# A change to a kernel

A Trainium2 kernel in Tile for eight cores. Each change is traced through the code before it is run; then its result is given, and at the end why.

## The inputs

From the reference program:

~~~python
D_MODEL = 1024
BATCH = 1
SEQ = 512
DEPTH = 2
HEAD_DIM = 64
FOX_HEADS = 8
DIFF_HEADS = 4
DIFF_VDIM = 2 * HEAD_DIM
Q_BLOCK = 128
ROPE_THETA = 10000.0
FOX_W = FOX_HEADS * HEAD_DIM
DIFF_QK_W = DIFF_HEADS * 2 * HEAD_DIM
DIFF_V_W = DIFF_HEADS * DIFF_VDIM
ATTN_IN_W = 3 * FOX_W + FOX_HEADS + 2 * DIFF_QK_W + DIFF_V_W
ATTN_CAT_W = FOX_W + DIFF_V_W
SSM_D_INNER = 2 * D_MODEL
SSM_HEAD_DIM = 64
SSM_HEADS = SSM_D_INNER // SSM_HEAD_DIM
SSM_GROUPS = 8
SSM_STATE = 128
SSM_CONV = 4
SSM_CHUNK = 128
SSM_CONV_DIM = SSM_D_INNER + 2 * SSM_GROUPS * SSM_STATE
SSM_IN_W = SSM_D_INNER + SSM_CONV_DIM + SSM_HEADS
D_FF = ((-(-8 * D_MODEL // 3)) + 255) // 256 * 256
NORM_EPS = 1e-6
GATED_NORM_EPS = 1e-5
N_ATTN_LAYERS = (DEPTH + 1) // 2
N_SSM_LAYERS = DEPTH // 2
kernel_name = "fox_diff_mamba2_hybrid_trunk"
_drawn_inputs = setup_float32
def setup_float32(seed: int = 0) -> dict:
    key = jax.random.key(0)
    k = jax.random.split(key, 20)
    nrm = jax.random.normal
    f32 = jnp.float32
    NA, NM = N_ATTN_LAYERS, N_SSM_LAYERS
    dt0 = jnp.exp(jax.random.uniform(k[11], (NM, SSM_HEADS), f32, math.log(1e-3), math.log(1e-1)))
    return {
        "x": nrm(k[0], (BATCH, SEQ, D_MODEL), f32),
        "norm_mix": 1.0 + 0.02 * nrm(k[1], (DEPTH, D_MODEL), f32),
        "norm_ffn": 1.0 + 0.02 * nrm(k[2], (DEPTH, D_MODEL), f32),
        "attn_w_in": nrm(k[3], (NA, D_MODEL, ATTN_IN_W), f32) * D_MODEL ** -0.5,
        "attn_b_forget": jax.random.uniform(k[4], (NA, FOX_HEADS), f32, 1.0, 4.0),
        "attn_w_out": nrm(k[5], (NA, ATTN_CAT_W, D_MODEL), f32) * ATTN_CAT_W ** -0.5,
        "diff_lambda": 0.1 * nrm(k[6], (NA, 4, HEAD_DIM), f32),
        "diff_subln": 1.0 + 0.02 * nrm(k[7], (NA, DIFF_VDIM), f32),
        "ssm_w_in": nrm(k[8], (NM, D_MODEL, SSM_IN_W), f32) * D_MODEL ** -0.5,
        "ssm_conv_w": nrm(k[9], (NM, SSM_CONV, SSM_CONV_DIM), f32) * SSM_CONV ** -0.5,
        "ssm_conv_b": 0.02 * nrm(k[10], (NM, SSM_CONV_DIM), f32),
        "ssm_dt_bias": dt0 + jnp.log(-jnp.expm1(-dt0)),
        "ssm_a_log": jnp.log(jax.random.uniform(k[12], (NM, SSM_HEADS), f32, 1.0, 16.0)),
        "ssm_d": 1.0 + 0.02 * nrm(k[13], (NM, SSM_HEADS), f32),
        "ssm_norm": 1.0 + 0.02 * nrm(k[14], (NM, SSM_D_INNER), f32),
        "ssm_w_out": nrm(k[15], (NM, SSM_D_INNER, D_MODEL), f32) * SSM_D_INNER ** -0.5,
        "ffn_w_gate": nrm(k[16], (DEPTH, D_MODEL, D_FF), f32) * D_MODEL ** -0.5,
        "ffn_w_up": nrm(k[17], (DEPTH, D_MODEL, D_FF), f32) * D_MODEL ** -0.5,
        "ffn_w_down": nrm(k[18], (DEPTH, D_FF, D_MODEL), f32) * D_FF ** -0.5,
        "final_norm": 1.0 + 0.02 * nrm(k[19], (D_MODEL,), f32),
    }
def setup_float32(seed=0):
    import zlib
    import numpy as np
    out = dict(_drawn_inputs(seed))
    spreads = {}
    factors = {'norm_ffn': 2.866,
     'diff_subln': 3.948,
     'ssm_conv_b': 3.219,
     'ssm_d': 6.618,
     'ssm_norm': 4.337,
     'final_norm': 2.839}
    for name, (base, spread) in spreads.items():
        noise = np.random.default_rng([zlib.crc32(name.encode()), seed]).standard_normal(out[name].shape)
        drawn = base * np.exp(spread * noise) if base else spread * noise
        out[name] = __import__('jax').numpy.asarray(drawn.astype(out[name].dtype))
    for name, factor in factors.items():
        out[name] = (out[name] * factor).astype(out[name].dtype)
    return out
def setup_inputs():
    return {k: jnp.asarray(v).astype(jnp.bfloat16) for k, v in setup_float32(0).items()}
~~~

## The kernel

This version passes the check below. Parts that the changes do not touch are left out, as marked.

~~~python
import math
import einops
import ml_dtypes
import numpy as np
import concourse.bass as bass
from concourse import mybir
BF = mybir.dt.bfloat16
F32 = mybir.dt.float32
FR = mybir.dt.float32r
AF = mybir.ActivationFunctionType
OP = mybir.AluOpType
AX = mybir.AxisListType.X
NEG = -1e30
DBG = {}
PRM = {}
class _View:
    def __init__(self, buf, steps, arr):
        self.buf, self.steps, self.arr = buf, steps, arr
    def _n(self, step, arr):
        return _View(self.buf, self.steps + [step], arr)
    def __getitem__(self, idx):
        i2 = idx if isinstance(idx, tuple) else (idx,)
        dummy = tuple(
            i if isinstance(i, (int, slice)) else slice(0, self.arr.shape[n]) for n, i in enumerate(i2)
        )
        arr = self.arr[dummy]
        for n, i in enumerate(i2):
            if not isinstance(i, (int, slice)):
                arr = _Box(self.arr, n, i, dummy).shrink()
        return self._n(lambda a: a[idx], arr)
    def rearrange(self, pat, **kw):
        return self._n(lambda a: a.rearrange(pat, **kw), einops.rearrange(self.arr, pat, **kw))
    def to_broadcast(self, shape):
        return self._n(lambda a: a.to_broadcast(shape), np.broadcast_to(self.arr, shape))
    def bitcast(self, dt):
        return self._n(lambda a: a.bitcast(dt), self.arr)
    def unsqueeze(self, d):
        return self._n(lambda a: a.unsqueeze(d), np.expand_dims(self.arr, d))
    @property
    def shape(self):
        return self.arr.shape
    def real(self):
        a = self.buf.tile()
        for s in self.steps:
            a = s(a)
        return a
    def box(self):
        lo, hi = int(self.arr.min()), int(self.arr.max())
        w = self.buf.width
        bits = np.zeros(w, np.uint8)
        bits[(self.arr[0] % w).ravel()] = 1
        return lo // w, hi // w, int.from_bytes(np.packbits(bits).tobytes(), "big")
class _Box:
    def __init__(self, arr, n, i, dummy):
        self.arr, self.n, self.i, self.dummy = arr, n, i, dummy
    def shrink(self):
        size = self.i.size if hasattr(self.i, "size") else 128
        d = list(self.dummy)
        d[self.n] = slice(0, size)
        return self.arr[tuple(d)]
class _Buf:
    def __init__(self, shape, dt, make, tag=None, ready=0.0, over=(), dyn=False):
        self.shape, self.dt, self.make, self.tag = list(shape), dt, make, tag
        self.width = int(np.prod(shape[1:]))
        self.arr = np.arange(int(np.prod(shape)), dtype=np.int32).reshape(shape)
        self._tile = None
        self.acc = []
        self.over = over
        self.psum = False
        self.users = []
        self.freed = None
    def tile(self):
        if self._tile is None:
            self._tile = self.make()
        return self._tile
    def __getitem__(self, idx):
        return _View(self, [], self.arr)[idx]
class _Op:
    __slots__ = ("eng", "calls", "dur", "lat", "deps", "succ", "prio", "start", "end", "idx", "bufs", "table", "bytes", "bonus", "inst", "fill", "cols")
class _Rec:
    def __init__(self):
        self.ops = []
        self.last_pe = None
        self.bonus = 0.0
        self.chain = []
        self.depth = 2
        self.join = False
    def add(self, eng, call, reads, writes, dur, lat, table=None, merge=None, nbytes=0):
        op = merge
        if op is None:
            op = _Op()
            op.eng, op.calls, op.dur, op.lat, op.deps, op.succ = eng, [], 0.0, lat, {}, []
            op.cols = 0
            op.idx, op.bufs, op.table, op.bytes, op.bonus, op.inst = len(self.ops), [], table, 0, self.bonus, None
            self.ops.append(op)
        op.calls.append(call)
        op.dur += dur
        op.bytes += nbytes
        for v, wr in [(r, False) for r in reads] + [(w, True) for w in writes]:
            b = v.buf
            box = v.box()
            if not b.acc:
                for o in b.over:
                    for a, _, _ in o.acc:
                        if a is not op:
                            op.deps[a.idx] = a
            for a, aw, ab in b.acc:
                if (wr or aw) and a is not op:
                    if box[0] <= ab[1] and ab[0] <= box[1] and box[2] & ab[2]:
                        op.deps[a.idx] = a
            b.acc.append((op, wr, box))
            if b not in op.bufs:
                op.bufs.append(b)
                b.users.append(op)
        return op
    def schedule(self, caps):
        ops = self.ops
        for op in ops:
            for a in op.deps.values():
                a.succ.append(op)
        for op in reversed(ops):
            op.prio = op.dur + op.lat + max((s.prio for s in op.succ), default=0.0)
        left = {op.idx: len(op.deps) for op in ops}
        avail = {}
        for op in ops:
            avail.setdefault(op.eng, [])
        for op in ops:
            if left[op.idx] == 0:
                avail[op.eng].append(op)
        free = dict.fromkeys(avail, 0.0)
        free["PE"] = 0.6
        slots = {t: [0.0] * n for t, n in caps.items()}
        holders = {}
        remaining = {}
        dma_free = 0.0
        table = None
        cols = {}
        sp_ends = []
        FILL, FILL_MIN = PRM.get("fill", 0.75), PRM.get("fmin", 0.2)
        def clock(t):
            k = int((t + 8.5) / 3.4133)
            if cols.get(k - 1, 0.0) < 3450:
                return 1.2
            return 2.4 if cols.get(k - 2, 0.0) < 3450 else 1.95
        order = []
        done = 0
        while done < len(ops):
            best = None
            for e, lst in avail.items():
                cand = []
                for op in lst:
                    t = free[e]
                    for a in op.deps.values():
                        t = max(t, a.end)
                    ok = True
                    need = {}
                    for b in op.bufs:
                        if b.tag is not None and b not in holders:
                            need[b.tag] = need.get(b.tag, 0) + 1
                    for tg, n in need.items():
                        fr = sorted(slots[tg])
# ... lines 162 to 170 left out
                if e in ("SP",):
                    t, op = min(cand, key=lambda c: c[1].idx)
                else:
                    t, op = max((c for c in cand if c[0] <= t0 + PRM.get("tol", 0.12)), key=lambda c: c[1].prio + c[1].bonus)
                if best is None or t < best[0]:
                    best = (t, e, op)
            assert best is not None, "no op can run: " + str({t: len(s) for t, s in slots.items()})
            t, e, op = best
            if e == "SP":
                if len(sp_ends) >= 8:
                    t = max(t, sp_ends[-8])
            avail[e].remove(op)
            op.start = t
            dur = op.dur
            if e == "ACT" and op.table is not None:
                if table not in op.table:
                    dur += 1.3
                    table = op.table[0]
            if e == "PE":
                gap = t - free["PE"] - 0.1
                nf = 0
                if gap > FILL_MIN:
                    nf = max(0, int(gap * (0.9 if t < 4.0 else FILL) / (256e-3 / clock(t - gap))))
                op.fill = nf
                tk = int((t - gap * 0.5 + 8.5) / 3.4133)
                cols[tk] = cols.get(tk, 0.0) + 256.0 * nf
                left_us, cur = op.dur * 1.95, t
                while left_us > 1e-9:
                    tk = int((cur + 8.5) / 3.4133)
                    room = (tk + 1) * 3.4133 - 8.5 - cur + 1e-6
                    done_us = min(left_us, room * clock(cur))
                    cols[tk] = cols.get(tk, 0.0) + done_us / (op.dur * 1.95) * op.cols
                    cur += done_us / clock(cur)
                    left_us -= done_us
                dur = cur - t
            free[e] = t + dur
            if op.bytes:
                s = max(t + (1.25 if e == "SP" else 0.25), dma_free)
                dma_free = s + op.bytes / 358e3
                op.end = dma_free + op.lat
                if e == "SP":
                    sp_ends.append(op.end)
            else:
                op.end = t + dur + op.lat
            for b in op.bufs:
                if b.tag is not None:
# ... lines 217 to 223 left out
                    if remaining[b] == 0:
                        slots[b.tag].append(max(u.end for u in b.users))
            order.append(op)
            done += 1
            for s in op.succ:
                left[s.idx] -= 1
                if left[s.idx] == 0:
                    avail[s.eng].append(s)
        order.sort(key=lambda o: o.start)
        self.est = max(o.end for o in ops)
        return order
def _real(x):
    return x.real() if isinstance(x, _View) else x
class _Eng:
    def __init__(self, rec, name, eng):
        self.rec, self.name, self.eng = rec, name, eng
    def __getattr__(self, meth):
        def f(*args, **kw):
            vs = [a for a in args if isinstance(a, _View)] + [a for a in kw.values() if isinstance(a, _View)]
            if "out" in kw:
                outs = [kw["out"]] if isinstance(kw["out"], _View) else []
            else:
                outs = [args[0]] if isinstance(args[0], _View) else []
            if kw.get("accum_out") is not None:
                outs.append(kw["accum_out"])
            ids = {id(o) for o in outs}
            reads = [v for v in vs if id(v) not in ids]
            fn = getattr(self.eng, meth)
            gate = None
            if self.name == "SP" and self.rec.chain:
                gate = self.rec.chain[max(0, len(self.rec.chain) - self.rec.depth)]
            def call():
                i = fn(*[_real(a) for a in args], **{k: _real(v) for k, v in kw.items()})
                op.inst = i
                if gate is not None:
                    self.rec.tc.add_manual_dep(
                        i.ins, gate.inst.ins.name,
                        mybir.DependencyInfo(mybir.DependencyClass.Sync, mybir.DependencyReason.DATA),
                        reason="load order",
                    )
            dur, lat, table, merge, nb = self.cost(meth, args, kw, outs, reads)
            op = self.rec.add(self.name, call, reads, outs, dur, lat, table, merge, nb)
            if gate is not None:
                op.deps[gate.idx] = gate
                if nb > 100000:
                    self.rec.chain.append(op)
            if self.name == "PE":
                op.cols += int(np.prod(outs[0].shape[1:]))
                self.rec.last_pe = (op, outs[0])
            return op
        return f
    def cost(self, meth, args, kw, outs, reads):
        o = outs[0] if outs else reads[0]
        n = int(np.prod(o.shape[1:])) if len(o.shape) > 1 else 1
        psum = any(v.buf.psum for v in outs + reads)
        f32 = any(v.buf.dt == F32 for v in outs + reads)
        if self.name == "PE":
            dur = max(n / 1.95, 30.0) / 1e3
            if meth in ("matmul", "transpose") and reads[0].buf.dt == F32:
                dur *= 4
            if meth == "matmul" and reads[0].buf.dt == FR:
                dur *= 2
            merge = None
            if (kw.get("start") is False or self.rec.join) and self.rec.last_pe is not None and not getattr(self.rec, "brk", False):
                lo, lv = self.rec.last_pe
                if lv.buf is o.buf and lo.idx == len(self.rec.ops) - 1:
                    merge = lo
            self.rec.brk = False
            return dur, 0.22, None, merge, 0
        if self.name == "DVE":
            k = 1 / 0.96
            if meth in ("tensor_tensor",) and not f32 and not psum:
                k /= 2
            elif meth in ("tensor_copy", "tensor_scalar", "memset") and not f32 and not psum:
                k /= 4
            if meth in ("reduce_sum",):
                n = int(np.prod(reads[0].shape[1:]))
            base = 0.13 if meth in ("tensor_scalar", "scalar_tensor_tensor") and n > 64 else 0.07
            if meth == "tensor_scalar" and psum:
                return 0.07 + n * 0.78e-3, 0.13, None, None, 0
            return base + n * k / 1e3, 0.13, None, None, 0
        if self.name == "ACT":
            fn = kw.get("func")
            table = None
            if fn == AF.Exp:
                table = (0, 6)
            elif fn == AF.Tanh:
                table = (0,)
            elif fn == AF.Ln:
                table = (6,)
            if fn == AF.Ln:
                return 1.4, 0.13, None, None, 0
            if fn == AF.Exp and outs[0].buf.nm == "scrap":
                return 1.4, 0.13, None, self.rec.ops[-1], 0
            dur = 0.06 + n / 1200 + (0.0 if any(v.buf.psum for v in reads) else 0.03)
            if kw.get("accum_out") is not None:
                dur += 0.15
            return dur, 0.145, table, None, 0
        if self.name == "POOL":
            if kw.get("op") == OP.pow:
                return 0.36 + 0.15 * n, 0.12, None, None, 0
            if meth == "memset":
                return 0.04 + n / 1280, 0.12, None, None, 0
            return 0.1 + n / 450, 0.12, None, None, 0
        if self.name == "SP":
            rows = 128 if not outs else o.shape[0]
            nb = n * rows * (4 if o.buf.dt == F32 else 2)
            run = o.shape[-1] * (4 if o.buf.dt == F32 else 2)
            if run < 512:
                nb = max(2 * nb, n * rows // o.shape[-1] * 158)
# ... lines 334 to 373 left out
def kernel(tc, ins, outs):
    nc = tc.nc
    rec = _Rec()
    rec.tc = tc
    V, S, G = _Eng(rec, "DVE", nc.vector), _Eng(rec, "ACT", nc.scalar), _Eng(rec, "POOL", nc.gpsimd)
    T, D = _Eng(rec, "PE", nc.tensor), _Eng(rec, "SP", nc.sync)
# ... lines 380 to 389 left out
    ) as sb_, tc.sbuf_pool(name="ep", bufs=1) as ep, tc.psum_pool(name="ps", bufs=1) as pp_:
        class Pool:
            def __init__(self, pool, rot, psum=False):
                self.pool, self.rot, self.psum = pool, rot, psum
            def tile(self, shape, dt, name, tag=None, bufs=None):
                tag = tag or name
                if self.rot:
                    bufs = bufs or 2
                    caps[tag] = max(caps.get(tag, 0), bufs)
                    b = _Buf(
                        shape, dt, lambda: self.pool.tile(list(shape), dt, name=name, tag=tag, bufs=caps[tag]), tag=tag
                    )
                else:
                    b = _Buf(shape, dt, lambda: self.pool.tile(list(shape), dt, name=name, tag=name, bufs=1))
                b.psum = self.psum
                b.nm = name
                return b
        wp, gp, sb, pp = Pool(wp_, False), Pool(gp_, False), Pool(sb_, True), Pool(pp_, True, True)
        eoff = {}
        ebufs = []
        def place(key, shape, dt, name, over):
            n = 1
            for d in shape[1:]:
                n *= d
            n = -(-n * (2 if dt == BF else 4) // 32) * 32
            o = eoff.get(key, 0)
            eoff[key] = o + n
            b = _Buf(shape, dt, lambda: ep.tile(list(shape), dt, name=name, offset=o), over=over)
            b.nm = name
            return b
        def early(shape, dt, name):
            b = place("e", shape, dt, name, ())
            ebufs.append(b)
            return b
        def late(shape, dt, name):
            return place("l", shape, dt, name, ebufs)
        def pmm(shape=(128, 512), dt=F32):
            return pp.tile(list(shape), dt, tag="mm", name="mm", bufs=3)
        def paux(shape=(128, 512), dt=F32):
            return pp.tile(list(shape), dt, tag="aux", name="aux", bufs=4)
        halfs = wp.tile([128, 256], BF, name="halfs")
        V.memset(halfs[:], 0.5)
        consts = wp.tile([128, 6, 128], BF, name="consts")
        ident, upper, negtri, perm, ones, negup = (consts[:, i, :] for i in range(6))
        identf = wp.tile([128, 128], FR, name="identf")
        ident32 = wp.tile([128, 128], F32, name="ident32")
        v1a = wp.tile([8, 128], BF, name="v1a")
        v1 = wp.tile([16, 128], BF, name="v1")
# ... lines 438 to 454 left out
        dmask = wp.tile([128, 512], BF, name="dmask")
# ... lines 456 to 458 left out
        bf_c = wp.tile([128, 1], BF, name="bf_c")
# ... lines 460 to 462 left out
        lamb = wp.tile([128, 256], BF, name="lamb")
# ... lines 464 to 467 left out
        v1s = wp.tile([1, 128], BF, name="v1s")
# ... lines 469 to 471 left out
        g_row = wp.tile([128, 128], BF, name="g_row")
# ... lines 473 to 483 left out
        w_ao_f = wp.tile([128, 4, 128], BF, name="w_ao_f")
        w_ao_d = wp.tile([128, 4, 128], BF, name="w_ao_d")
# ... lines 486 to 490 left out
        def tload(out, in_):
            tiny.append((out, in_))
        def some(n):
            for _ in range(min(n, len(tiny))):
                o, i = tiny.pop(0)
                D.dma_start(out=o, in_=i)
        v2 = wp.tile([24, 128], BF, name="v2")
# ... lines 498 to 509 left out
        sv = wp.tile([128, 3, 4], BF, name="sv")
# ... lines 511 to 515 left out
        def load_ffn(i):
            al = late if i else (lambda sh, dt, name: wp.tile(sh, dt, name=name))
# ... lines 518 to 524 left out
            def load_d(gate=None):
                if gate is not None:
                    rec.chain = [gate]
                wd = ins["ffn_w_down"][i].rearrange("(r q) f -> r q f", r=8)
                for a, n in ((0, 8), (8, 8), (16, 6)):
                    D.dma_start(
                        out=d[:, a:a + n, :].rearrange("q a f -> q (a f)"),
                        in_=wd[:, 16 * a:16 * (a + n), :].rearrange("r (p a) f -> r p (a f)", p=16),
                    )
# ... lines 534 to 538 left out
        w_s = wp.tile([128, 8, 772], BF, name="w_s")
        wsi = ins["ssm_w_in"][0].rearrange("(k p) f -> p k f", p=128)
        L8 = {}
        def ssm_loads(gate):
            rec.chain = [gate]
            D.dma_start(out=w_s[:, :, 0:256], in_=wsi[:, :, bass.ds(pid * 256 + 2048, 256)])
            D.dma_start(out=w_s[:, :, 256:384], in_=wsi[:, :, bass.ds(pid * 128 + 4096, 128)])
            D.dma_start(out=w_s[:, :, 384:512], in_=wsi[:, :, bass.ds(pid * 128 + 5120, 128)])
            D.dma_start(out=w_s[:, :, 512:768], in_=wsi[:, :, bass.ds(pid * 256, 256)])
            D.dma_start(out=w_s[:, :, 768:772], in_=wsi[:, :, bass.ds(pid * 4 + 6144, 4)])
        def late_loads():
            L8["ut"] = late([128, 4, 515], BF, name="ut")
            G.memset(L8["ut"][:, :, 0:3], 0.0)
            L8["w_so"] = late([128, 16, 128], BF, name="w_so")
        def out_loads(gate):
            rec.chain = [gate]
            D.dma_start(out=L8["w_so"][:], in_=ins["ssm_w_out"][0].rearrange("(k p) f -> p k f", p=128))
            load_ffn(1)()
        rec.bonus = PRM.get("prep", 12.0)
        V.tensor_copy(identf[:], ident)
        G.tensor_copy(out=ident32[:], in_=ident)
        nhalf = wp.tile([128, 16], F32, name="nhalf")
        scrap = wp.tile([128, 1], F32, name="scrap")
        G.memset(nhalf[:], -0.5)
        vc1 = wp.tile([128, 16], F32, name="vc1")
        t = paux((128, 512), BF)
        T.transpose(t[:, 0:1], v1s[:], ident[0:1, 0:1])
        V.tensor_copy(vc1[:, 0:1], t[:, 0:1])
        ta = paux((128, 512), BF)
        T.transpose(ta[:, 0:8], v1a[:], ident[0:8, 0:8])
        vca = wp.tile([128, 8], F32, name="vca")
        V.tensor_copy(vca[:], ta[:, 0:8])
# ... lines 571 to 573 left out
        subln8 = wp.tile([128, 1], F32, name="subln8")
# ... lines 575 to 577 left out
        lp = wp.tile([128, 2, 64], F32, name="lp")
        lv = lamb[:].rearrange("p (a b c) -> p a b c", a=2, b=2)
        V.tensor_tensor(out=lp[:], in0=lv[:, :, 0, :], in1=lv[:, :, 1, :], op=OP.mult)
        ls = wp.tile([128, 4], F32, name="ls")
        V.reduce_sum(ls[:, 0:2], lp[:], axis=AX)
        S.activation(out=ls[:, 2:4], in_=ls[:, 0:2], func=AF.Exp)
        nlam = wp.tile([128, 1], F32, name="nlam")
        V.tensor_tensor(out=nlam[:], in0=ls[:, 3:4], in1=ls[:, 2:3], op=OP.subtract)
        V.tensor_scalar(out=nlam[:], in0=nlam[:], scalar1=-lam_init, scalar2=None, op0=OP.add)
        bfc = wp.tile([128, 1], F32, name="bfc")
        V.tensor_copy(bfc[:], bf_c[:])
        def late_vectors():
            t = paux((128, 512), BF)
            T.transpose(t[:, 0:5], v1[0:5, :], ident[0:5, 0:5])
            V.tensor_copy(vc1[:, 8:13], t[:, 0:5])
        sel = wp.tile([64, 4], BF, name="sel")
        rowhl = [wp.tile([64, 2, 128], BF, name=f"rowhl{h}") for h in range(2)]
        vc2 = wp.tile([128, 24], F32, name="vc2")
        L8["dg"] = late([128, 20, 128], BF, name="dg")
        svf = wp.tile([128, 3, 4], F32, name="svf")
        nA = wp.tile([128, 4], F32, name="nA")
        dcol = wp.tile([128, 2], F32, name="dcol")
        dgd = late([128, 2, 128], BF, name="dgd")
        def ssm_prep():
            for h in range(2):
                G.memset(rowhl[h][:], 0.0)
            V.tensor_tensor(out=sel[:], in0=ident[0:64, 0:4], in1=ident[0:64, 4:8], op=OP.add)
            V.tensor_tensor(out=sel[:], in0=sel[:], in1=ident[0:64, 32:36], op=OP.add)
            t = paux((128, 512), BF)
            T.transpose(t[:, 0:20], v2[0:20, :], ident[0:20, 0:20])
# ... lines 608 to 613 left out
            V.tensor_copy(svf[:], sv[:])
            S.activation(out=nA[:], in_=svf[:, 1, :], func=AF.Exp)
            V.tensor_scalar(out=nA[:], in0=nA[:], scalar1=-1.0, scalar2=None, op0=OP.mult)
            for j in range(2):
# ... lines 618 to 620 left out
        YD = [gp.tile([128, 8, 128], BF, name=f"yd{h}") for h in range(2)]
        XG = [[gp.tile([128, 8, 256], BF, name=f"xg{s}{h}") for h in range(2)] for s in range(2)]
        XG.append(XG[0])
        ST = [[gp.tile([128, 8, 2], F32, name=f"st{s}{h}") for h in range(2)] for s in range(3)]
        HF = [[gp.tile([128, 8, 256], BF, name=f"hf{h}{m}") for m in range(3)] for h in range(2)]
        YS = [[gp.tile([128, 2, 8, 128], BF, name=f"ys{h}{m}") for m in range(2)] for h in range(2)]
        YF = [YS[h][0][:].rearrange("p q r f -> p (q r f)")[:, 0:1024].rearrange("p (a f) -> p a f", a=4) for h in range(2)]
        XF = [
            [XG[1][h][:].rearrange("p a b -> p (a b)").rearrange("p (j r f) -> p j r f", j=2, r=8)[:, j] for j in range(2)]
            for h in range(2)
        ]
        ST3 = [[gp.tile([128, 8, 1], F32, name=f"sf{h}{j}") for j in range(2)] for h in range(2)]
        shared = [*YD, *sum(XG[:2], []), *sum(ST, []), *sum(ST3, []), *sum(HF, []), *sum(YS, [])]
        xres = wp.tile([128, 512], F32, name="xres")
        nsem = 2 * (2 + 3 + 3 + 6 + 2 + 4)
        live = {}
        SPREAD = "R (p a) f -> S (R p) a f"
        def gather(dst, src, pat="R p f -> S p R f"):
            def call():
                cc = live["cc"]
                sem = live["sems"].pop(0)
                d, s_ = dst.real(), src.real()
                sizes = {"p": 16} if "(R p)" in pat else None
                inc = cc.remote_dma_broadcast_einops(d, s_, remote_sem=sem, repeat=pat, sizes=sizes)
                cc.wait_inc(sem, inc, acquire=[d])
            n = int(np.prod(dst.shape)) * (4 if dst.buf.dt == F32 else 2)
            rec.add("POOL", call, [src], [dst], 0.06, 0.6, nbytes=n)
        def bcast_row(rt, want05):
            p = paux((128, 256))
# ... lines 650 to 654 left out
            rb = sb.tile([128, 256], F32, name="rb")
            S.activation(out=rb[:], in_=p[:], func=AF.Copy)
            rb05 = None
            if want05:
                rb05 = sb.tile([128, 256], F32, name="rb05")
                S.activation(out=rb05[:], in_=p[:], func=AF.Copy, scale=0.5)
            return rb, rb05
        def pow_rstd(dst, src, n, scale, eps):
            w = src.shape[-1]
            ms = sb.tile([128, 4], F32, name="ms")
            V.tensor_scalar(out=ms[:, 0:n], in0=src, scalar1=scale, scalar2=eps, op0=OP.mult, op1=OP.add)
            G.tensor_tensor(out=dst, in0=ms[:, 0:n], in1=nhalf[:, 0:n], op=OP.pow)
        def norm_in(st, want05=True):
            tot = sb.tile([128, 2], F32, name="tot")
            V.reduce_sum(tot[:], st[:].rearrange("p r j -> p j r"), axis=AX)
            rt = sb.tile([128, 2], FR, name="rt")
            G.tensor_tensor(out=rt[:], in0=tot[:], in1=nhalf[:, 0:2], op=OP.pow)
            rb, rb05 = bcast_row(rt, want05)
            return rt, rb, rb05
        def pre_x(h, g):
            xrg = sb.tile([128, 256], F32, name="xrg")
            S.activation(out=xrg[:], in_=xres[:, h * 256:(h + 1) * 256], func=AF.Copy, scale=g)
            return xrg
        def send_x(s, h, g, xrg, upd):
            xr = xres[:, h * 256:(h + 1) * 256]
            xs = sb.tile([128, 256], BF, name="xs")
            V.scalar_tensor_tensor(out=xs[:], in0=upd, scalar=g, in1=xrg[:], op0=OP.mult, op1=OP.add)
            gather(XG[s][h][:], xs[:])
            V.tensor_tensor(out=xr, in0=upd, in1=xr, op=OP.add)
            sq = sb.tile([128, 256], BF, name="sq")
            S.activation(out=sq[:], in_=xr, func=AF.Square)
            p = paux((128, 2))
            for j in range(2):
                T.matmul(p[:, j:j + 1], sq[:, j * 128:(j + 1) * 128], ones[:, 0:1], start=True, stop=True)
            st = sb.tile([128, 2], F32, name="stl")
            V.tensor_scalar(
                out=st[:], in0=p[:], scalar1=1.0 / 1024, scalar2=1e-6 / 8, op0=OP.mult, op1=OP.add
            )
            gather(ST[s][h][:], st[:])
        def ln1p(e):
            S.activation(out=e[:], in_=e[:], func=AF.Ln, bias=1.0)
            S.activation(out=scrap[:], in_=nhalf[:, 0:1], func=AF.Exp)
        xg0 = early([128, 8, 512], BF, name="xg0")
        ss = wp.tile([128, 4], F32, name="ss")
        rt0 = wp.tile([128, 4], FR, name="rt0")
        junk = early([128, 1024], BF, name="junk")
        def xin_half(h):
            for j in range(2):
                b = 2 * h + j
                S.activation(out=junk[:], in_=xt[:, b, :], func=AF.Square, accum_out=ss[:, b:b + 1])
            pow_rstd(rt0[:, 2 * h:2 * h + 2], ss[:, 2 * h:2 * h + 2], 2, 1.0 / 1024, 1e-6)
            for kk in range(4):
# ... lines 707 to 711 left out
                for k2 in range(2):
# ... lines 713 to 718 left out
                    else:
                        S.activation(
                            out=xg0[:, k, h * 256:(h + 1) * 256], in_=p[:, k2, :], func=AF.Copy, scale=g0[k]
                        )
        fqT = wp.tile([64, 512], BF, name="fqT")
        fkT = wp.tile([64, 512], BF, name="fkT")
        dkT = wp.tile([128, 512], BF, name="dkT")
        dqT = wp.tile([128, 2, 128], BF, name="dqT")
        vt = wp.tile([128, 4, 192], BF, name="vt")
        lfh = wp.tile([128, 4], BF, name="lfh")
        lfl = wp.tile([128, 4], BF, name="lfl")
        nb = wp.tile([128, 512], F32, name="nb")
        nbm = wp.tile([128, 512], F32, name="nbm")
        ff = wp.tile([128, 4], F32, name="ff")
        def rope(dst, praw, rbs, cos, sin, n):
            raw = sb.tile([128, 256], BF, name="rraw")
            V.tensor_tensor(out=raw[:, 0:n], in0=praw, in1=rbs, op=OP.mult)
            p = paux((128, 256))
            T.matmul(p[:, 0:n], perm, raw[:, 0:n], start=True, stop=True)
            a = sb.tile([128, 256], F32, name="ra", bufs=1)
            b = sb.tile([128, 256], F32, name="rbb", bufs=1)
            G.tensor_tensor(out=a[:, 0:n], in0=raw[:, 0:n], in1=cos, op=OP.mult)
            V.tensor_tensor(out=b[:, 0:n], in0=p[:, 0:n], in1=sin, op=OP.mult)
            V.tensor_tensor(out=dst, in0=a[:, 0:n], in1=b[:, 0:n], op=OP.add)
        def attn_proj(h):
            c0 = h * 256
# ... lines 745 to 747 left out
            for j in range(2):
# ... lines 749 to 753 left out
                    )
                V.tensor_scalar(
                    out=ff[:, b:b + 1], in0=p[:, j:j + 1], scalar1=rt[:, j:j + 1].bitcast(F32), scalar2=bfc[:],
                    op0=OP.mult, op1=OP.add,
                )
            z = ff[:, 2 * h:2 * h + 2]
            e = sb.tile([128, 2], F32, name="lse")
            S.activation(out=e[:], in_=z, func=AF.Abs)
            S.activation(out=e[:], in_=e[:], func=AF.Exp, scale=-1.0)
            ln1p(e)
            lf = sb.tile([128, 2], F32, name="lf")
            V.scalar_tensor_tensor(out=lf[:], in0=z, scalar=0.0, in1=e[:], op0=OP.min, op1=OP.subtract)
            V.tensor_copy(lfh[:, 2 * h:2 * h + 2], lf[:])
            V.tensor_tensor(out=lfl[:, 2 * h:2 * h + 2], in0=lf[:], in1=lfh[:, 2 * h:2 * h + 2], op=OP.subtract)
            p = paux((128, 256))
            mm = []
            for b in range(2 * h, 2 * h + 2):
                for l in (lfh, lfl):
                    lb = l[:, b:b + 1].to_broadcast([128, 128])
# ... lines 773 to 780 left out
            if h:
                S.activation(
                    out=nb[:, c0:c0 + 256], in_=p[:], func=AF.Identity, scale=-8.0, bias=nb[:, c0 - 1:c0]
                )
            else:
                S.activation(out=nb[:, c0:c0 + 256], in_=p[:], func=AF.Copy, scale=-8.0)
            for q in range(2):
                s0 = c0 + q * 128
                V.tensor_tensor(out=nbm[:, s0:s0 + 128], in0=nb[:, s0:s0 + 128], in1=negtri, op=OP.add)
            p = pmm()
            for k in range(8):
# ... lines 792 to 807 left out
        def attn_val(h):
            rt = rt0[:, 2 * h:2 * h + 2]
            for j in range(2):
                b = 2 * h + j
                p = pmm()
                for k in range(8):
                    T.matmul(
                        p[:, 0:192], xg0[:, k, b * 128:(b + 1) * 128], w_at[:, k, 384:576],
                        start=k == 0, stop=k == 7,
                    )
                S.activation(out=vt[:, b, :], in_=p[:, 0:192], func=AF.Copy, scale=rt[:, j:j + 1].bitcast(F32))
        def softmax_part(ps, adds, W, stage):
            sc = sb.tile([128, 512], F32, name="sc", tag="sc", bufs=3)
            nm = sb.tile([128, 2], F32, name="nm", bufs=4)
            if len(adds) == 1:
                a, lo, hi = adds[0]
                V.tensor_tensor_reduce(
                    out=sc[:, lo:hi], in0=ps[:, lo:hi], in1=a, scale=-0.125, scalar=3e38,
                    op0=OP.add, op1=OP.min, accum_out=nm[:, 0:1],
                )
            else:
                for i, (a, lo, hi) in enumerate(adds):
                    V.tensor_tensor_reduce(
                        out=sc[:, lo:hi], in0=ps[:, lo:hi], in1=a, scale=-0.125, scalar=3e38,
                        op0=OP.add, op1=OP.min, accum_out=nm[:, i:i + 1],
                    )
                V.tensor_tensor(out=nm[:, 0:1], in0=nm[:, 0:1], in1=nm[:, 1:2], op=OP.min)
            pr = sb.tile([128, 512], BF, name="pr", bufs=3)
            rs = sb.tile([128, 1], F32, name="rs", bufs=4)
            S.activation(
                out=pr[:, 0:W], in_=sc[:, 0:W], func=AF.Exp, scale=-1.0, bias=nm[:, 0:1], accum_out=rs[:]
            )
            r = sb.tile([128, 1], F32, name="rr", bufs=4)
            V.reciprocal(r[:], rs[:])
            return pr, r
        yd_s = [sb.tile([128, 128], BF, name=f"yds{h}", bufs=1) for h in range(2)]
        yf_s = [sb.tile([64, 256], BF, name=f"yfs{h}", bufs=1) for h in range(2)]
        def attn_core(h):
            W = 256 * (h + 1)
            prs = []
            for c in range(2):
# ... lines 849 to 853 left out
                dgm = sb.tile([128, 128], BF, name="dgm", bufs=4)
# ... lines 855 to 869 left out
            wT = sb.tile([128, 512], BF, name="wT", bufs=3)
# ... lines 871 to 876 left out
            ob = sb.tile([128, 128], BF, name="ob")
            so = sb.tile([128, 2], F32, name="so")
            S.activation(out=ob[:], in_=po[:], func=AF.Square, accum_out=so[:, 0:1])
            ob2 = sb.tile([128, 128], BF, name="ob2")
            V.tensor_copy(ob2[:], po[:])
            pow_rstd(so[:, 1:2], so[:, 0:1], 1, 1.0 / 128, 1e-6)
            dgm = sb.tile([128, 128], BF, name="dgm", bufs=4)
# ... lines 884 to 888 left out
            for j in range(2):
                qb = 2 * h + j
                W = (qb + 1) * 128
# ... lines 892 to 897 left out
                dgm = sb.tile([128, 128], BF, name="dgm", bufs=4)
# ... lines 899 to 905 left out
                wT = sb.tile([128, 512], BF, name="wT", bufs=3)
# ... lines 907 to 914 left out
        def xres_init():
            p = paux((128, 512), BF)
            for b in range(4):
                T.transpose(p[:, b * 128:(b + 1) * 128], xo[:, b, :], ident)
            V.tensor_copy(xres[:], p[:])
# ... lines 920 to 935 left out
        def ffn_up(i, s, h):
# ... lines 937 to 940 left out
            for m, (a, n) in enumerate(((0, 128), (128, 128), (256, 96))):
# ... lines 942 to 948 left out
                gn = sb.tile([128, 256], BF, name="gn")
                V.tensor_tensor(out=gn[0:n, :], in0=pg[0:n, 0:256], in1=rb05[0:n, :], op=OP.mult)
                th = sb.tile([128, 256], BF, name="th")
                S.activation(out=th[0:n, :], in_=gn[0:n, :], func=AF.Tanh)
                sg = sb.tile([128, 256], BF, name="sg")
                V.scalar_tensor_tensor(
                    out=sg[0:n, :], in0=th[0:n, :], scalar=1.0, in1=gn[0:n, :], op0=OP.add, op1=OP.mult
                )
                y = sb.tile([128, 256], BF, name="yy", bufs=4)
                V.tensor_tensor(out=y[0:n, :], in0=pu[0:n, 0:256], in1=sg[0:n, :], op=OP.mult)
                gather(HF[h][m][:, 0:n // 16, :], y[0:n, :], SPREAD)
        def ffn_down(h):
            xrg = pre_x(h, g_mix1)
            p = pmm()
            for m, n in enumerate((8, 8, 6)):
                rec.brk = True
                for a in range(n):
                    T.matmul(
                        p[:, 0:256], w_d[0][:, 8 * m + a, :], HF[h][m][:, a, :],
                        start=m == 0 and a == 0, stop=m == 2 and a == 5,
                    )
            tmp = sb.tile([128, 256], F32, name="dtmp")
            V.tensor_tensor(out=tmp[:], in0=p[:, 0:256], in1=rbs[(0, h)][:], op=OP.mult)
            send_x(1, h, g_mix1, xrg, tmp[:])
        def ffn_down_fin(h):
# ... lines 974 to 977 left out
            xT = sb.tile([128, 2, 128], F32, name="xT")
            S.activation(out=xT[:], in_=pT[:], func=AF.Copy)
            for j in range(2):
                p = pmm()
                for m, n in enumerate((8, 8, 6)):
                    rec.brk = True
                    for a in range(n):
                        T.matmul(
                            p[:, 0:128], HF[h][m][:, a, j * 128:(j + 1) * 128], w_d[1][:, 8 * m + a, :],
                            start=m == 0 and a == 0, stop=m == 2 and a == 5,
                        )
                xn = sb.tile([128, 128], F32, name="xn")
                V.scalar_tensor_tensor(
                    out=xn[:], in0=p[:, 0:128], scalar=rts[(1, h)][:, j:j + 1].bitcast(F32), in1=xT[:, j, :],
                    op0=OP.mult, op1=OP.add,
                )
                sq = sb.tile([128, 128], F32, name="sqf")
                st = sb.tile([128, 2], F32, name="stl")
                V.tensor_tensor_reduce(
                    out=sq[:], in0=xn[:], in1=xn[:], scale=1.0 / 1024, scalar=1e-6 / 8, op0=OP.mult, op1=OP.add,
                    accum_out=st[:, 0:1],
                )
                gather(ST3[h][j][:], st[:, 0:1])
                xs = sb.tile([128, 128], BF, name="xsf")
# ... lines 1002 to 1005 left out
        def ssm_half(h):
# ... lines 1007 to 1018 left out
            if h == 0:
                out_loads(rec.last_pe[0])
            dz = sb.tile([128, 2, 4], F32, name="dz")
            for j in range(2):
                V.scalar_tensor_tensor(
                    out=dz[:, j, :], in0=pd[:, j, :], scalar=rt[:, j:j + 1].bitcast(F32), in1=svf[:, 0, :],
                    op0=OP.mult, op1=OP.add,
                )
            e = sb.tile([128, 2, 4], F32, name="dte")
            S.activation(out=e[:], in_=dz[:], func=AF.Abs)
            S.activation(out=e[:], in_=e[:], func=AF.Exp, scale=-1.0)
            ln1p(e)
            dt = sb.tile([128, 2, 4], F32, name="dt")
            V.scalar_tensor_tensor(out=dt[:], in0=dz[:], scalar=0.0, in1=e[:], op0=OP.max, op1=OP.add)
            adt = sb.tile([128, 2, 4], F32, name="adt")
            V.tensor_tensor(out=adt[:], in0=dt[:], in1=nA[:].unsqueeze(1).to_broadcast([128, 2, 4]), op=OP.mult)
            ahl = sb.tile([128, 2, 2, 4], BF, name="ahl")
            V.tensor_copy(ahl[:, :, 0, :], adt[:])
            V.tensor_tensor(out=ahl[:, :, 1, :], in0=adt[:], in1=ahl[:, :, 0, :], op=OP.subtract)
            pr = paux((8, 2, 128))
            for j in range(2):
# ... lines 1040 to 1051 left out
            nacs = sb.tile([128, 2, 4], F32, name="nacs")
            V.tensor_scalar(out=nacs[:], in0=pc[:], scalar1=-1.0, scalar2=None, op0=OP.mult)
            sil = sb.tile([128, 4, 256], BF, name="sil")
            for q in range(4):
# ... lines 1056 to 1068 left out
                th = sb.tile([128, 256], BF, name="th")
                S.activation(out=th[:], in_=p2[:, 0:256], func=AF.Tanh)
                V.scalar_tensor_tensor(
                    out=sil[:, q, :], in0=th[:], scalar=1.0, in1=p2[:, 0:256], op0=OP.add, op1=OP.mult
                )
            szs = sb.tile([128, 2, 256], BF, name="szs")
            for q in range(2):
# ... lines 1076 to 1080 left out
                zl = sb.tile([128, 256], BF, name="gn")
                V.tensor_tensor(out=zl[:], in0=p[:, 0:256], in1=rb[:], op=OP.mult)
                th = sb.tile([128, 256], BF, name="th")
                S.activation(out=th[:], in_=zl[:], func=AF.Tanh, scale=0.5)
                V.scalar_tensor_tensor(
                    out=szs[:, q, :], in0=th[:], scalar=1.0, in1=zl[:], op0=OP.add, op1=OP.mult
                )
            gt = sb.tile([128, 2, 256], BF, name="gt")
            for j in range(2):
                c = 2 * h + j
                tk = slice(j * 128, (j + 1) * 128)
                BT, CT = sil[:, 2, tk], sil[:, 3, tk]
                pa = paux((128, 4, 128))
                if c:
# ... lines 1095 to 1102 left out
                    E = sb.tile([128, 4, 128], BF, name="E")
                    S.activation(out=E[:], in_=pe[:], func=AF.Exp)
                    eend = sb.tile([128, 4], F32, name="eend")
                    S.activation(out=eend[:], in_=pe[:, :, 127], func=AF.Exp)
                T.matmul(
                    pa[:], ident, negup.unsqueeze(1).to_broadcast([128, 4, 128]), start=True, stop=False
# ... lines 1109 to 1114 left out
                L = sb.tile([128, 4, 128], BF, name="L")
# ... lines 1116 to 1120 left out
                X = sb.tile([128, 4, 64], BF, name="X")
# ... lines 1122 to 1125 left out
                Bt = sb.tile([128, 128], BF, name="Bt")
                S.activation(out=Bt[:], in_=pt[:, 2, :], func=AF.Copy)
                Xd = sb.tile([128, 4, 64], BF, name="Xd")
# ... lines 1129 to 1133 left out
                cbm = sb.tile([128, 128], BF, name="cbm")
                V.tensor_copy(cbm[:], pcb[:])
                Gm = sb.tile([128, 4, 128], BF, name="Gm")
# ... lines 1137 to 1139 left out
                CE = None
                if c:
                    CE = sb.tile([128, 4, 128], BF, name="CE")
# ... lines 1143 to 1146 left out
                for q in range(2):
                    T.matmul(py[:, q, :], dgd[:, q, :], sil[:, q, tk], start=True, stop=False)
                    rec.join = True
                    for hh in range(2):
                        o = py[hh * 64:hh * 64 + 64, q, :]
                        H = 2 * q + hh
# ... lines 1153 to 1170 left out
                sq = sb.tile([128, 2, 128], BF, name="gsq")
# ... lines 1172 to 1175 left out
                rg = sb.tile([128, 1], FR, name="rg")
# ... lines 1177 to 1179 left out
                yo = sb.tile([128, 2, 128], BF, name="yo")
# ... lines 1181 to 1185 left out
        def ssm_out(h):
            xrg = pre_x(h, g_ffn[1])
            p = pmm()
            for j in range(2):
                rec.brk = True
                for r in range(8):
                    for q in range(2):
                        T.matmul(
                            p[:, j * 128:(j + 1) * 128], L8["w_so"][:, 2 * r + q, :], YS[h][j][:, q, r, :],
                            start=r == 0 and q == 0, stop=r == 7 and q == 1,
                        )
            send_x(2, h, g_ffn[1], xrg, p[:, 0:256])
        def fin_out(h):
            for j in range(2):
                tot = sb.tile([128, 1], F32, name="totf")
                V.reduce_sum(tot[:], ST3[h][j][:].rearrange("p r j -> p j r"), axis=AX)
                rt = sb.tile([128, 1], F32, name="rtf")
                G.tensor_tensor(out=rt[:], in0=tot[:], in1=nhalf[:, 0:1], op=OP.pow)
                b = 2 * h + j
                o = YS[h][j][:].rearrange("p q r f -> p (q r f)")[:, 0:1024]
                src = XF[h][j].rearrange("p r f -> p (r f)")
                V.tensor_scalar(out=o, in0=src, scalar1=rt[:], scalar2=None, op0=OP.mult)
                D.dma_start(out=outs[0][0][b * 128:(b + 1) * 128, :], in_=o)
# ... lines 1209 to 1226 left out
        for si, (late_half, fn, arg) in enumerate(stages):
# ... lines 1228 to 1230 left out
        wps = pp.tile([128, 512], F32, tag="warm", name="warm", bufs=1)
        def fill(n):
            for _ in range(n):
                nc.tensor.matmul(
                    wps.tile()[:, 0:256], halfs.tile()[:, 0:128], halfs.tile()[:], start=True, stop=True
                )
# ... lines 1237 to 1243 left out
        E = mybir.EngineType
        real = [t.tile() for t in shared]
# ... lines 1246 to 1252 left out
~~~

## The check

Each version is built for the chip and then run in the instruction-level simulator with its race detector on. The run must end, and the outputs must be finite and agree with the reference within bounds. A version can fail by a data race, a semaphore race, a deadlock, NaN or inf, wrong values, a read of memory that it has not written, or a refusal by the build. The simulator fills memory that was never written with NaN and refuses most reads of bytes that still belong to an earlier tile. Tile gives a tile its slot at its first write; tiles of one tag take their slots in the order in which the code first writes them, while other ready work may be reordered; a deadlock over slots is found when the kernel is built. The race detector takes semaphore waits and drains, with what follows from them, as order. Queue order serves between TensorE's matmuls and transposes, except in the row-tile case below; on another engine it does not order a compute instruction's write after an earlier compute instruction's read, whatever the distance. It also counts as data races, when nothing orders them, two engines on one PSUM bank and 32-partition quadrant, reads included; two matmuls from different row tiles of one tiling mode into one bank and quadrant; and two Pool instructions in which different Q7 cores both read or both write the same 16 partitions, the cores being counted from each operand's start partition. A wait on an engine's compute instruction covers its earlier compute instructions. Most reads of SBUF or PSUM bytes last written under another tensor's name are refused, padding included.

## Change 1, to the kernel above

~~~diff
--- before.py
+++ after.py
@@ -76,7 +76,7 @@
     def __getitem__(self, idx):
         return _View(self, [], self.arr)[idx]
 class _Op:
-    __slots__ = ("eng", "calls", "dur", "lat", "deps", "succ", "prio", "start", "end", "idx", "bufs", "table", "bytes", "bonus", "inst", "fill", "cols")
+    __slots__ = ("eng", "calls", "dur", "lat", "deps", "succ", "prio", "start", "end", "idx", "bufs", "table", "bytes", "bonus", "inst", "fill", "cols", "pre")
 class _Rec:
     def __init__(self):
         self.ops = []
@@ -90,7 +90,7 @@
         if op is None:
             op = _Op()
             op.eng, op.calls, op.dur, op.lat, op.deps, op.succ = eng, [], 0.0, lat, {}, []
-            op.cols = 0
+            op.cols, op.pre = 0, 0.0
             op.idx, op.bufs, op.table, op.bytes, op.bonus, op.inst = len(self.ops), [], table, 0, self.bonus, None
             self.ops.append(op)
         op.calls.append(call)
@@ -133,7 +133,7 @@
         holders = {}
         remaining = {}
         dma_free = 0.0
-        table = None
+        table = 6
         cols = {}
         sp_ends = []
         FILL, FILL_MIN = PRM.get("fill", 0.75), PRM.get("fmin", 0.2)
@@ -149,7 +149,7 @@
             for e, lst in avail.items():
                 cand = []
                 for op in lst:
-                    t = free[e]
+                    t = free[e] + op.pre
                     for a in op.deps.values():
                         t = max(t, a.end)
                     ok = True
@@ -180,6 +180,7 @@
                 if len(sp_ends) >= 8:
                     t = max(t, sp_ends[-8])
             avail[e].remove(op)
+            t -= op.pre
             op.start = t
             dur = op.dur
             if e == "ACT" and op.table is not None:
@@ -311,10 +312,6 @@
                 table = (0,)
             elif fn == AF.Ln:
                 table = (6,)
-            if fn == AF.Ln:
-                return 1.4, 0.13, None, None, 0
-            if fn == AF.Exp and outs[0].buf.nm == "scrap":
-                return 1.4, 0.13, None, self.rec.ops[-1], 0
             dur = 0.06 + n / 1200 + (0.0 if any(v.buf.psum for v in reads) else 0.03)
             if kw.get("accum_out") is not None:
                 dur += 0.15
@@ -558,7 +555,6 @@
         V.tensor_copy(identf[:], ident)
         G.tensor_copy(out=ident32[:], in_=ident)
         nhalf = wp.tile([128, 16], F32, name="nhalf")
-        scrap = wp.tile([128, 1], F32, name="scrap")
         G.memset(nhalf[:], -0.5)
         vc1 = wp.tile([128, 16], F32, name="vc1")
         t = paux((128, 512), BF)
@@ -634,6 +630,9 @@
         xres = wp.tile([128, 512], F32, name="xres")
         nsem = 2 * (2 + 3 + 3 + 6 + 2 + 4)
         live = {}
+        rec.add(
+            "ACT", lambda: nc.scalar.preload_act_table_set("natural_log_exp_and_others"), [], [], 1.28, 0.0
+        ).bonus = 1e3
         SPREAD = "R (p a) f -> S (R p) a f"
         def gather(dst, src, pat="R p f -> S p R f"):
             def call():
@@ -691,9 +690,16 @@
                 out=st[:], in0=p[:], scalar1=1.0 / 1024, scalar2=1e-6 / 8, op0=OP.mult, op1=OP.add
             )
             gather(ST[s][h][:], st[:])
-        def ln1p(e):
-            S.activation(out=e[:], in_=e[:], func=AF.Ln, bias=1.0)
-            S.activation(out=scrap[:], in_=nhalf[:, 0:1], func=AF.Exp)
+        def ln1p_exp_abs(e, z):
+            def call():
+                er, zr = e.real(), z.real()
+                nc.scalar.preload_act_table_set("natural_log_exp_and_others")
+                nc.scalar.activation(out=er, in_=zr, func=AF.Abs)
+                nc.scalar.activation(out=er, in_=er, func=AF.Exp, scale=-1.0)
+                nc.scalar.activation(out=er, in_=er, func=AF.Ln, bias=1.0)
+                nc.scalar.preload_act_table_set("exp_and_others")
+            op = rec.add("ACT", call, [z], [e], 1.28 + 0.6 + 1.28, 0.145 - 1.28, (0,))
+            op.pre = 1.28
         xg0 = early([128, 8, 512], BF, name="xg0")
         ss = wp.tile([128, 4], F32, name="ss")
         rt0 = wp.tile([128, 4], FR, name="rt0")
@@ -760,7 +766,7 @@
             e = sb.tile([128, 2], F32, name="lse")
             S.activation(out=e[:], in_=z, func=AF.Abs)
             S.activation(out=e[:], in_=e[:], func=AF.Exp, scale=-1.0)
-            ln1p(e)
+            S.activation(out=e[:], in_=e[:], func=AF.Ln, bias=1.0)
             lf = sb.tile([128, 2], F32, name="lf")
             V.scalar_tensor_tensor(out=lf[:], in0=z, scalar=0.0, in1=e[:], op0=OP.min, op1=OP.subtract)
             V.tensor_copy(lfh[:, 2 * h:2 * h + 2], lf[:])
@@ -1025,9 +1031,7 @@
                     op0=OP.mult, op1=OP.add,
                 )
             e = sb.tile([128, 2, 4], F32, name="dte")
-            S.activation(out=e[:], in_=dz[:], func=AF.Abs)
-            S.activation(out=e[:], in_=e[:], func=AF.Exp, scale=-1.0)
-            ln1p(e)
+            ln1p_exp_abs(e[:], dz[:])
             dt = sb.tile([128, 2, 4], F32, name="dt")
             V.scalar_tensor_tensor(out=dt[:], in0=dz[:], scalar=0.0, in1=e[:], op0=OP.max, op1=OP.add)
             adt = sb.tile([128, 2, 4], F32, name="adt")
~~~

### Trace

1. The diff, hunk by hunk.
   - `_Op.__slots__` gains `pre`, and `add` sets `op.cols, op.pre = 0, 0.0`.
   - `schedule` starts with `table = 6`. A candidate's time becomes `free[e] + op.pre`, and after the pick `t -= op.pre` runs before `op.start = t`.
   - `cost` loses its special Ln and scrap branches.
   - The `scrap` tile [128,1] F32 goes.
   - A `rec.add("ACT", ...)` with no operands loads `natural_log_exp_and_others`, with bonus 1e3.
   - `ln1p` is replaced by `ln1p_exp_abs(e, z)`: one op holding preload, Abs, Exp, Ln and preload, with `pre` = 1.28.
   - `attn_proj` now issues Ln directly on `lse`.
   - `ssm_half` calls `ln1p_exp_abs(e[:], dz[:])` on tags `dte` and `dz`, shape [128,2,4] F32.

2. Slots and `pre`. Every op is created in `add`, so `op.pre` always exists. A merged op keeps its first value. This closes at `op.cols, op.pre = 0, 0.0`.

3. The operand-free op. Does `add` tolerate empty lists? The loop over reads and writes runs zero times, `deps` is `{}` and `bufs` is `[]`. `left` is 0, so it enters `avail["ACT"]` at once. `add` returns the op, so `.bonus = 1e3` is legal. Its `inst` stays None, but gates are taken from `rec.chain`. The printed chains are set by `rec.chain = [gate]`, with gates such as `rec.last_pe[0]`, and grow only by large SP loads. No printed line reads `inst` of this op. Lines 162-170 and 217-223 are left out. The preload call's exact signature is not printed, and the Trainium skill does not say how it is spelled.

4. Activation tables. Is any function run under a set that lacks it? The Trainium skill's ScalarE page puts both exp and ln in `natural_log_exp_and_others`, tanh in `exp_and_others`, and cheap functions such as abs in every set. It also states that a load is normally put before each activation that needs one. The combined op runs Exp and Ln under the first set, then preloads the set that holds Exp and Tanh. In `attn_proj`, Abs, Exp and Ln all fit the first set. The values stay log(1+exp(-|z|)), as before. Closed for the numbers.

5. `scrap`. The printed uses were the tile, the merge test in `cost`, and the body of `ln1p`; all three are removed. Both `ln1p(e)` calls are replaced. The merged Exp carried no data anyone reads, and no wait depended on its result. Nothing is left dangling in the printed lines.

6. The in-place chain on `e`. Abs writes `er` from `zr`, then Exp and Ln update `er`, all on ScalarE through tile views, so the tracked RAW dependencies put waits between them. Operands are fp32 in SBUF, and bias 1.0 and scale -1.0 are as before. `e.real()` and `z.real()` obtain the tiles when the call runs. `dz` and `dte` have two slots each by `bufs = bufs or 2` and two halves, so slot pressure does not arise.

7. Emission order. Does the new start time keep a producer ahead of its reader? Previously `t >= a.end` for each dependency and `op.start = t`, so `order.sort(key=lambda o: o.start)` placed every producer first. Now the pick has `t = max(free + 1.28, a.end)`, and the stored start is `t - 1.28 = max(free, a.end - 1.28)`.

8. Numbers for the producer. `dz[:, j, :]` is written by DVE `scalar_tensor_tensor` with n = 4. Its base is 0.07 because n > 64 is false, so duration is 0.07 + 4/960 = 0.074 and latency 0.13. Hence `a.end = a.start + 0.204`.
   - ACT free since 50.0, second `dz` write starting at 52.0: `a.end` = 52.204, t = max(51.28, 52.204) = 52.204, start = 50.924. The combined op sorts ahead of both `dz` writes (the j = 0 write starts near 51.9).
   - ACT free at 51.5: t = 52.78, start = 51.5, still before 52.0.
   - ACT free at 52.3: t = 53.58, start = 52.3, after the writes.
   So the order holds only if ScalarE's previous op ends no earlier than the last `dz` write starts.

9. Does another line repair that? `left` reaching zero only makes the op a candidate; it does not bound its start. The sort comes after, with no dependency in its key. The dictionary `op.deps` is not consulted after picking in the printed part. The emission loop is in left-out lines 1237-1252, but the calls are one closure: the preload cannot be emitted early without the Abs that reads `zr`.

10. Does ScalarE stay busy there? `dz` needs `rt` and the `pd` matmuls. `rt` comes from `reduce_sum` and a GpSimd pow, modelled at 0.36 + 0.15*2 = 0.66 plus latency. The `rb` copy needs a broadcast matmul after `rt`, so it is later than `rt`. The Tanh ops on `p2` need convolution work first. The visible ACT work beforehand includes the other half's `pre_x` and Square, about 0.3 each. An idle ScalarE when `dz` is written is therefore likely in at least one half. If `rb` becomes a candidate first with t below free + 1.28, it is taken and pushes `free` past the writes, which would save that half. Lines 1007-1018 are left out, so this is likely rather than certain.

11. Consequence. With the closure emitted first, Abs reads a `dz` tile that no earlier instruction wrote. The tracker takes program order, so it sees a read followed later by the writes, a WAR and not a RAW. No wait for the data exists. Each half has its own `dz` tile, so the bytes are unwritten or from another tile.

12. Weighing. Tables, the removed tile and the operand-free op close. The finding is the back-dated start: step 9 finds no printed line that restores order, and step 10 makes the condition likely but dependent on the schedule. The expected first symptom is a read of the never-written `dz`. If ScalarE is busy at both `dz` writes, the version passes.

Verdict before the run: it reads memory that it has not written, or goes out of bounds (chance of passing: 42 in 100).

### Result

The version read memory that it had not written, or went out of bounds.

~~~text
concourse.bass_interp.WorkerFailure: Worker process crashed during simulation: 3 (exit code 1), 4 (exit code 1), 5 (exit code 1), 6 (exit code 1), 8 (exit code 1)
Worker 3 raised RuntimeError: Attempt to read data for sbuf tensor dz_1483 (id: 274) accessed memory that's uninitialized
(The other workers' errors are in this exception's `raised`, and on stderr.)
~~~

## Trying a fix

Steps 7 to 11 found it. `dz_1483` is the `dz` tile, read by the closure's Abs before its DVE writes. `t -= op.pre` back-dates `op.start`, and `order.sort` uses that start alone. Adding `pre` in the sort key restores producer order and keeps the modelled preload overlap.

~~~diff
--- before.py
+++ after.py
@@ -231,5 +231,5 @@
                 if left[s.idx] == 0:
                     avail[s.eng].append(s)
-        order.sort(key=lambda o: o.start)
+        order.sort(key=lambda o: o.start + o.pre)
         self.est = max(o.end for o in ops)
         return order
~~~

The combined op now sorts no earlier than its dependency-ready time, at least 0.13 after the last `dz` write's start. Its reader starts at least 2.025 after its back-dated start, still beyond the key's 1.28, and the next ScalarE op comes 3.16 after. No tile or semaphore is added. What remains is a second fault hidden by the first, such as activation tables or slot order in left-out lines, so a pass is likely. Chance of passing: 88 in 100.

The patched version passed the check.

The run confirms that ordering by `o.start + o.pre` lets the version pass the simulator's check; it was not run on a chip. The patch cures the fault: both `dz` writes are emitted before the closure, so Tile sees the data to wait for. It gives up nothing of the change: the modelled start stays back-dated and both preloads remain. No number in the try needs correcting, and no other printed sort shares the slip.

## Why change 1 failed

Emission order fixes program order, and Tile derives its waits from that order; this comes from the code. Before the change `op.start` was never earlier than any `a.end`, so the sort by start alone put every producer first. A chip would be harmed too: no semaphore would make Abs wait for `dz`, and the Trainium skill says that engines synchronize only through semaphores.

The trace in hindsight. The forecast named the failure that came, and steps 7 to 9 decided it. Step 10 was a likelihood that rested partly on left-out lines; the result settles that the closure was emitted ahead of at least one `dz` write, so ScalarE was modelled as free early enough there. Step 9 left the emission loop open; the patched version changes the sort key alone and passes, so nothing else had to be mended for the check. Step 3's doubt about the preload call is settled for the build and the simulator, since the patched version keeps it.

To carry over. When a change backdates an op's modelled start in a scheduler that sorts by start to emit code, recompute the sort key against the start of every op it depends on. A key below one of them emits the dependent op first; a reader emitted ahead of its producer gets no wait for the data.
